# A change to a kernel

A Trainium2 kernel in Tile. Each change is traced through the code before it is run; then its result is given, and at the end why.

## The inputs

From the reference program:

~~~python
D_MODEL = 2048
BATCH = 1
SEQ = 256
DEPTH = 2
GRID_W = 64
CTX_LEN = 256
D_POOL = D_MODEL // 2
D_ATTN = D_MODEL // 2
D_MIX = D_POOL + D_ATTN
POOL_WINDOWS = (2, 4, 8, 16)
N_POOL_GROUPS = len(POOL_WINDOWS)
POOL_GROUP = D_POOL // N_POOL_GROUPS
DIFF_HEAD_DIM = 64
N_DIFF_HEADS = D_ATTN // (2 * DIFF_HEAD_DIM)
V_HEAD_DIM = 2 * DIFF_HEAD_DIM
ROPE_PAIRS = DIFF_HEAD_DIM // 4
ROPE_BASE = 10000.0
Q_BLOCK = 128
EPS = 1e-6
O_POOL_V = 0
O_POOL_G = O_POOL_V + D_POOL
O_Q = O_POOL_G + D_POOL
O_K = O_Q + D_ATTN
O_V = O_K + D_ATTN
O_ATTN_G = O_V + D_ATTN
D_IN = O_ATTN_G + D_ATTN
DEPTH_2 = 1
N_MEM = 256
RET_HEADS = 8
RET_QK_DIM = 128
RET_V_DIM = 256
D_RET_QK = RET_HEADS * RET_QK_DIM
D_RET_V = RET_HEADS * RET_V_DIM
RET_CHUNK = 128
RNN_WIDTH = D_MODEL
RNN_BLOCKS = 16
RNN_BLOCK = RNN_WIDTH // RNN_BLOCKS
RNN_CONV = 4
RG_C = 8.0
XA_HEADS = 4
XA_HEAD_DIM = D_MODEL // XA_HEADS
D_FF = 5632
FFN_CONV = 3
NORM_EPS = 1e-6
GN_EPS = 1e-5
MAX_POS_OFFSET = 1024
def setup_inputs(seed=0):
    out = dict(first_inputs(seed))
    for name, value in second_inputs(seed + 1).items():
        if name != "x":
            out[name + "_2"] = value
    return out
def setup_inputs(seed=0):
    import zlib
    import numpy as np
    out = dict(_drawn_inputs(seed))
    spreads = {}
    factors = {'norm_w': 3.715,
     'pool_scale': 5.678,
     'q_norm_w': 8.0,
     'k_norm_w': 8.0,
     'lambda_q1': 2.942,
     'lambda_q2': 2.676,
     'lambda_k2': 3.469,
     'subln_w': 20.636,
     'norm_mix_w_2': 8.0,
     'ret_gn_w_2': 54.577,
     'rnn_conv_b_2': 51.295,
     'rg_w_a_2': 2.829,
     'rg_b_a_2': 200.0,
     'rg_b_x_2': 64.0,
     'norm_xa_w_2': 37.03,
     'norm_mem_w_2': 36.611,
     'norm_ffn_w_2': 37.057,
     'ffn_conv_b_2': 64.0,
     'final_norm_w_2': 20.086}
    for name, (base, spread) in spreads.items():
        noise = np.random.default_rng([zlib.crc32(name.encode()), seed]).standard_normal(out[name].shape)
        drawn = base * np.exp(spread * noise) if base else spread * noise
        out[name] = __import__('jax').numpy.asarray(drawn.astype(out[name].dtype))
    for name, factor in factors.items():
        out[name] = (out[name] * factor).astype(out[name].dtype)
    return out
~~~

## The kernel

This version passes the check below. Parts that the changes do not touch are left out, as marked.

~~~python
import math
from collections import deque
from contextlib import ExitStack
import numpy as np
import concourse.bass as bass
import concourse.tile as tile
from concourse import mybir
F32 = mybir.dt.float32
F32R = mybir.dt.float32r
I32 = mybir.dt.int32
AF = mybir.ActivationFunctionType
ALU = mybir.AluOpType
PSUM = bass.MemoryType.PSUM
DRAM = bass.MemoryType.DRAM
P = 128
D = 2048
KT = D // P
T = 256
EPS = 1e-6
GN_EPS = 1e-5
RG_C = 8.0
D_FF = 5632
O_POOL_V, O_POOL_G, O_Q, O_K, O_V, O_G = 0, 1024, 2048, 3072, 4096, 5120
POOL_WINDOWS = (2, 4, 8, 16)
RSQRT_MAGIC = 0x5F3759DF
ROUND_MAGIC = 12582912.0
XA_SCALE = 512 ** -0.5
def shape_constants():
    c = {}
    c["c_ident"] = np.eye(P, dtype=np.float32)
    c["c_ones"] = np.ones((P, P), np.float32)
    sel = np.zeros((P, 2), np.float32)
    for g in range(4):
# ... lines 34 to 39 left out
    row, col = (t // 64).astype(f32), (t % 64).astype(f32)
    ar, ac = row[:, None] * inv, col[:, None] * inv
    cs = np.concatenate([np.cos(ar), np.cos(ar), np.cos(ac), np.cos(ac)], 1)
    sn = np.concatenate([-np.sin(ar), np.sin(ar), -np.sin(ac), np.sin(ac)], 1)
    c["c_rope"] = np.stack([cs, sn], 0).astype(f32).reshape(2, 2, P, 64)
    edge = np.zeros((4, 2, 8), np.float32)
    for g, w in enumerate(POOL_WINDOWS):
        h = w // 2
        for i in range(h):
            edge[g, 0, i] = 1.0 / (i + h)
            edge[g, 1, i] = 1.0 / min(w, h + (h - i))
    c["c_edge"] = edge.reshape(64)
    m = np.arange(P)[:, None]
    n = np.arange(2 * P)[None, :]
    dec = np.zeros((8, P, 2 * P), np.float32)
    for h in range(8):
        gamma = 1.0 - 2.0 ** (-5.0 - h)
        dec[h] = np.where(n >= m, gamma ** np.maximum(n - m, 0).astype(np.float64) * P ** -0.5, 0.0)
    c["c_decay"] = dec
    c["c_invf"] = f32(10000.0) ** (-np.arange(0, 64, dtype=f32) * f32(2.0) / f32(P))
    return c
class Side:
    def __init__(self):
        self.q = deque()
    def add(self, gen):
        self.q.append(gen)
    def pump(self, n=1):
        while n > 0 and self.q:
            try:
                next(self.q[0])
                n -= 1
            except StopIteration:
                self.q.popleft()
    def drain(self, gen=None):
        while self.q and (gen is None or gen in self.q):
            self.pump(1)
def build(nc, tc, I, out, stop=None, probe=None):
    with ExitStack() as ctx:
        _build(ctx, nc, tc, I, out, stop, probe)
def _build(ctx, nc, tc, I, out, stop, probe):
    pe, dve, act, pool, sp = nc.tensor, nc.vector, nc.scalar, nc.gpsimd, nc.sync
    NST, NW = 6, 5
    PRI_E = 300
    cst = ctx.enter_context(tc.tile_pool(name="cst", bufs=1))
    wst = ctx.enter_context(tc.tile_pool(name="wst", bufs=NST))
    wsp = ctx.enter_context(tc.tile_pool(name="wsp", bufs=NW))
    blkp = ctx.enter_context(tc.tile_pool(name="blk", bufs=24))
    s2p = ctx.enter_context(tc.tile_pool(name="s2", bufs=11))
    smp = ctx.enter_context(tc.tile_pool(name="sm", bufs=32))
    accp = ctx.enter_context(tc.tile_pool(name="acc", bufs=4, space=PSUM))
    psp = ctx.enter_context(tc.tile_pool(name="ps", bufs=2, space=PSUM))
    tpp = ctx.enter_context(tc.tile_pool(name="tp", bufs=2, space=PSUM))
    drp = ctx.enter_context(tc.tile_pool(name="dr", bufs=1, space=DRAM))
    def blk(shape, dt=F32):
        return blkp.tile(list(shape), dt, tag="blk", name="blk")
    def s2(shape, dt=F32):
        return s2p.tile(list(shape), dt, tag="s2", name="s2")
    def sm(n):
        if n <= 8:
            return smp.tile([P, n], F32, tag="sm", name="sm")
        return smp.tile([P, n], F32, tag="sml", name="sml", bufs=6)
    def acc(shape=(P, 512)):
        return accp.tile(list(shape), F32, tag="acc", name="acc")
    def ps(shape=(P, 512)):
        return psp.tile(list(shape), F32, tag="ps", name="ps")
    def tp(shape=(P, 512)):
        return tpp.tile(list(shape), F32, tag="tp", name="tp")
    def const(shape, name, dt=F32):
        return cst.tile(list(shape), dt, tag=name, name=name)
    def dram(shape, name):
        return drp.tile(list(shape), F32, tag=name, name=name)
    def mm(o, l, r, start, stop):
        pe.matmul(o, l, r, start=start, stop=stop, skip_group_check=True)
    def tt(o, a, b, op, eng=dve):
        eng.tensor_tensor(out=o, in0=a, in1=b, op=op)
    def stt(o, a, s, b, op0, op1, eng=dve):
        eng.scalar_tensor_tensor(out=o, in0=a, scalar=s, in1=b, op0=op0, op1=op1)
    def ts(o, a, s1, op0, s2_=None, op1=None, eng=dve):
        if op1 is None:
            eng.tensor_scalar(out=o, in0=a, scalar1=s1, scalar2=None, op0=op0)
        else:
            eng.tensor_scalar(out=o, in0=a, scalar1=s1, scalar2=s2_, op0=op0, op1=op1)
    def actf(o, a, f, **kw):
        act.activation(out=o, in_=a, func=f, **kw)
    MUL, ADD, SUB = ALU.mult, ALU.add, ALU.subtract
    def flat2(t):
        names = "abcd"[:len(t.shape) - 1]
        return t.rearrange(f"p {' '.join(names)} -> p ({' '.join(names)})")
    def bc(ap, axis, n):
        u = ap.unsqueeze(axis)
        shape = list(u.shape)
        shape[axis] = n
        return u.to_broadcast(shape)
    def rstd(ss, k, inv_n, eps):
        v, y, t = sm(k), sm(k), sm(k)
        ts(v, ss, inv_n, MUL, eps, ADD)
        ts(y.bitcast(I32), v.bitcast(I32), 1, ALU.logical_shift_right)
        ts(y.bitcast(I32), y.bitcast(I32), -1, MUL, RSQRT_MAGIC, ADD)
        for _ in range(3):
            tt(t, y, y, MUL)
            stt(t, t, -0.5, v, MUL, MUL)
            stt(y, t, 1.5, y, ADD, MUL)
        return y
    units = []
    def w_loads(w, rows, cols):
        n0, res = 0, []
        for c0, n in cols:
            res.append((n0, n, w[rows[0]:rows[1], c0:c0 + n].rearrange("(k p) n -> p k n", p=P)))
            n0 += n
        return res
    def plan_w(key, w, cols, groups=range(4)):
        for u, g in enumerate(groups):
            units.append(("w", (key, u), w_loads(w, (g * 512, (g + 1) * 512), cols)))
    def plan_ada(l, i):
        c, g = divmod(i, 4)
        units.append(("a", ("ada", l, i), w_loads(I["w_ada"][l], (g * 512, (g + 1) * 512), [(c * 512, 512)])))
    class Stream:
        def __init__(self):
            self.pos = self.loaded = self.splitted = 0
            self.st, self.w = {}, {}
        def _loads(self):
            while self.loaded < 2 * len(units):
                j = self.loaded - NST
                if j >= 0 and not (j < self.pos or (units[j // 2][0] == "w" and j < self.splitted)):
                    break
                t = wst.tile([P, 2, 512], F32, tag="st", name="st")
                i, h = divmod(self.loaded, 2)
                for n0, n, src in units[i][2]:
                    sp.dma_start(t[:, :, n0:n0 + n], src[:, 2 * h:2 * h + 2])
                self.st[self.loaded] = t
                self.loaded += 1
        def prefetch(self):
            self._loads()
        def _ahead(self):
            while self.splitted < self.loaded:
                j = self.splitted
                if units[j // 2][0] == "w":
                    if len(self.w) == NW:
                        break
                    st = self.st.pop(j)
                    hi = wsp.tile([P, 2, 512], F32R, tag="hi", name="hi")
                    lo = wsp.tile([P, 2, 512], F32R, tag="lo", name="lo")
                    act.copy(hi, st)
                    tt(lo, st, hi.bitcast(F32), SUB)
                    self.w[j] = (hi, lo)
                self.splitted += 1
                self._loads()
        def half(self, key, h):
            j = self.pos
            assert j % 2 == h and units[j // 2][1] == key, (units[j // 2][1], key)
            self._loads()
            self._ahead()
            self.pos += 1
            return self.st.pop(j) if units[j // 2][0] == "a" else self.w.pop(j)
    W = Stream()
    side = Side()
    heads = Side()
    N_FIRST = 6
    L0_ada = [(0, i) for i in range(32, 48)] + [(1, i) for i in range(48)]
    def plan():
        for i in range(N_FIRST):
            plan_ada(0, i)
        for i in range(28):
            c, u = divmod(i, 4)
            g = c % 4
            nm = "xa_w_k_2" if c < 4 else "xa_w_v_2"
            units.append(("w", ((nm, g), u), w_loads(I[nm][0], (u * 512, (u + 1) * 512), [(g * 512, 512)])))
            if i + N_FIRST < 32:
                plan_ada(0, i + N_FIRST)
        for l in range(2):
            a = len(units)
            for hp in range(4):
                plan_w(("qk", l, hp), I["w_in"][l], [(O_Q + hp * 256, 256), (O_K + hp * 256, 256)])
                plan_w(("vg", l, hp), I["w_in"][l], [(O_V + hp * 256, 256), (O_G + hp * 256, 256)])
            for g in range(4):
                plan_w(("pool", l, g), I["w_in"][l], [(O_POOL_V + g * 256, 256), (O_POOL_G + g * 256, 256)])
            for c in range(4):
                plan_w(("wout", l, c), I["w_out"][l], [(c * 512, 512)], (2, 3, 0, 1))
            if l == 0:
                ws = units[a:]
                del units[a:]
                for w, (al, ai) in zip(ws, L0_ada):
                    units.append(w)
                    plan_ada(al, ai)
                plan_w(("xa_w_v_2", 3), I["xa_w_v_2"][0], [(3 * 512, 512)])
        w2 = I["w_in_2"][0]
        for p_ in range(4):
            plan_w(("rqk", p_), w2, [(p_ * 256, 256), (1024 + p_ * 256, 256)])
            plan_w(("rv", p_), w2, [(2048 + p_ * 512, 512)])
            plan_w(("rg", p_), w2, [(4096 + p_ * 512, 512)])
        for c in range(4):
            plan_w(("xr", c), w2, [(6144 + c * 512, 512)])
            plan_w(("yr", c), w2, [(8192 + c * 512, 512)])
            plan_w(("ga", c), w2, [(10240 + c * 512, 512)])
            plan_w(("pret", c), I["w_proj_ret_2"][0], [(c * 512, 512)])
        for c in range(4):
            plan_w(("gb", c), w2, [(12288 + c * 512, 512)])
            plan_w(("prnn", c), I["w_proj_rnn_2"][0], [(c * 512, 512)])
        for c in range(4):
            plan_w(("mix", c), I["w_mix_out_2"][0], [(c * 512, 512)])
        for c in range(4):
            plan_w(("xq", c), I["xa_w_q_2"][0], [(c * 512, 512)])
        for c in range(4):
            plan_w(("xo", c), I["xa_w_o_2"][0], [(c * 512, 512)])
        for h0, h1 in FFN_HALVES:
            for j in range(h0 // 2, h1 // 2):
                plan_w(("up", j), I["ffn_w_up_2"][0], [(j * 256, 256), (D_FF + j * 256, 256)])
            for c in range(4):
                plan_w(("down", h0, c), I["ffn_w_down_2"][0], [(c * 512, 512)], range(h0 // 4, h1 // 4))
    FFN_HALVES = ((0, 24), (24, 44))
    plan()
    def gemm(key, nu, outs, acts, kts, hook):
        for u in range(nu):
            first, last = u == 0, u == nu - 1
            for h in range(2):
                whi, wlo = W.half((key, u), h)
                for mode, o, tk, wc, fb in outs:
                    for j in range(2):
                        ah, al = acts(kts[4 * u + 2 * h + j])
                        ah, al = ah[:, tk], al[:, tk]
                        wh, wl = whi[:, j, wc], wlo[:, j, wc]
                        if mode == "A":
                            seq = ((ah, wh), (ah, wl), (al, wh))
                        else:
                            seq = ((wh, ah), (wh, al), (wl, ah))
                        e = h + j
                        for n, (l, r) in enumerate(seq):
                            mm(o, l, r, first and e == 0 and n == 0 and fb, last and e == 2 and n == 2)
                hook(u, h)
    sl = slice
    def outs_B(banks, tk, wcol0=0, n=None):
        res, i = [], 0
        for b in banks:
            for j in range(b.shape[1]):
                res.append(("B", b[:, j], tk, sl(wcol0 + i * P, wcol0 + (i + 1) * P), j == 0))
                i += 1
        return res
    XALL = sl(0, T)
    ident = const([P, P], "ident")
    identr = const([P, P], "identr", F32R)
    ones = const([P, P], "ones")
    selt = const([P, 2], "sel")
    edge = const([P, 64], "edge")
    sp.dma_start(ident, I["c_ident"])
    act.copy(identr, ident)
    cs = const([P, 2 * KT + 30], "cs")
    pool.memset(cs, 0.0)
    vrows = [
        ("c", I["c"].rearrange("o (k p) -> (o k) p", p=P)),
        ("c_ctx", I["c_ctx"].rearrange("(k p) -> k p", p=P)),
        ("norm_mem", I["norm_mem_w_2"].rearrange("o (k p) -> (o k) p", p=P)),
        ("gn", I["ret_gn_w_2"].rearrange("o (k p) -> (o k) p", p=P)),
        ("norm_w", I["norm_w"].rearrange("l (k p) -> (l k) p", p=P)),
        ("b_ada", I["b_ada"].rearrange("l (k p) -> (l k) p", p=P)),
        ("pool_scale", I["pool_scale"].rearrange("l (k p) -> (l k) p", p=P)),
        ("subln", I["subln_w"]),
# ... lines 296 to 310 left out
    ngr = (tot + P - 1) // P
    vcol = const([P, ngr * P], "vcol")
    def vc(nm, i, n=1):
        return vcol[:, voff[nm] + i:voff[nm] + i + n]
    def load_rows(g, vr):
        pos = 0
        for nm, ap in vrows:
            r, n = 0, ap.shape[0]
            while r < n:
                o = pos % P
                k = min(n - r, P - o)
                if pos // P == g:
                    (pool if g else (sp if nm in ("c", "c_ctx") else act)).dma_start(vr[o:o + k], ap[r:r + k])
                pos += k
                r += k
    def load_vectors():
        for g in range(ngr):
            rows = min(P, tot - g * P)
            if g:
                vr = s2([P, P])
                load_rows(g, vr)
            else:
                vr = vr0
            t = tp([P, P])
            pe.transpose(t[:, :rows], vr[:rows], ident[:rows, :rows])
            act.copy(vcol[:, g * P:g * P + rows], t[:, :rows])
            yield
    mods = [const([P, 48, 2], f"mod{l}") for l in range(2)]
    Acoef = [const([P, KT, 2], f"Ac{l}") for l in range(2)]
    ada_acc = {}
    def ada_unit(l, i):
        c, g = divmod(i, 4)
        st = [W.half(("ada", l, i), h) for h in range(2)]
        b = tp()
        for j in range(4):
            k = 2 * (4 * g + j)
            mm(b[32 * j:32 * j + 32], cs[:, k:k + 32], st[j // 2][:, j % 2], True, True)
        if g == 0:
            ada_acc[0] = s2([P, 512])
            act.copy(ada_acc[0], b)
        else:
            tt(ada_acc[0], ada_acc[0], b, ADD)
        if g == 3:
            side.add(ada_fin(l, c, ada_acc[0]))
    def ada_fin(l, c, a):
        yield
        b = tp([P, 4, 2])
        for n in range(4):
            mm(b[:, n], a[:, n * P:(n + 1) * P], selt, True, True)
        tt(mods[l][:, 4 * c:4 * c + 4], b, bc(vc("b_ada", 48 * l + 4 * c, 4), 2, 2), ADD)
        if c in (4, 5, 6, 7):
            k = 4 * (c - 4)
            stt(Acoef[l][:, k:k + 4], mods[l][:, 4 * c:4 * c + 4], 1.0,
                bc(vc("norm_w", 16 * l + k, 4), 2, 2), ADD, MUL)
    def bcast_free(r, nt, dst):
        dg = s2([P, nt, P])
        for t in range(nt):
            ts(dg[:, t], ident, r[:, t:t + 1], MUL)
        b = tp([P, nt * P])
        for t in range(nt):
            mm(b[:, t * P:(t + 1) * P], ones, dg[:, t], True, True)
        act.copy(dst, b)
    def token_sums(ssacc, nt):
        b = tp([P, nt])
        for t in range(nt):
            mm(b[:, t:t + 1], ssacc[:, t * P:(t + 1) * P], ones[:, 0:1], True, True)
        return b
    XT = dram([KT // 2, P, 2, 512], "XT")
    KTD = dram([KT // 2, P, 2, T], "KTD")
    VD = dram([2, P, D], "VD")
    MEMD = dram([KT // 2, P, 2, T], "MEMD")
    def token_loads(srcs, half):
        res = []
        for s in srcs:
            t = blk([P, 1024])
            act.dma_start(t, s[:, half * 1024:(half + 1) * 1024])
            res.append(t)
        return res
    def tok_tiles(a):
        return [a[0, t * P:(t + 1) * P] for t in range(2)]
    mem_acts = [None] * 8
    rbm = const([P, 512], "rb")
    vr0 = s2([P, P])
    load_rows(0, vr0)
    W.prefetch()
    mem_tok = [token_loads(tok_tiles(I["mem_2"]), i) for i in range(2)]
    def mem_prep():
        h = mem_tok
        ss = sm(4)
        junk = blk([P, 1024])
        for t in range(2):
            for i in range(2):
                actf(junk, h[i][t], AF.Square, accum_out=ss[:, 2 * t + i:2 * t + i + 1])
        s_ = sm(2)
        tt(s_, ss[:, 0::2], ss[:, 1::2], ADD)
        r = rstd(s_, 2, 1.0 / D, EPS)
        rb = rbm[:, 0:T]
        bcast_free(r, 2, rb)
        for k2 in range(8):
            b = tp([P, 2, T])
            for j in range(2):
                k = 2 * k2 + j
                for t in range(2):
                    pe.transpose(b[:, j, t * P:(t + 1) * P], h[k // 8][t][:, (k % 8) * P:(k % 8 + 1) * P], ident)
            u = s2([P, 2, T])
            a = blk([P, 2, 2, T], F32R)
            for j in range(2):
                stt(u[:, j], b[:, j], vc("norm_mem", 2 * k2 + j), rb, MUL, MUL)
            act.copy(a[:, :, 0], u)
            tt(a[:, :, 1], u, a[:, :, 0].bitcast(F32), SUB)
            pool.dma_start(MEMD[k2], u)
            mem_acts[k2] = a
    def pair_acts(lst):
        return lambda k: (lst[k // 2][:, k % 2, 0], lst[k // 2][:, k % 2, 1])
    xT = [None] * 8
    def x_prep():
        srcs = tok_tiles(I["ctx"]) + tok_tiles(I["x"])
        ss = sm(8)
        for half in range(2):
            h = token_loads(srcs, half)
            for t in range(4):
                junk = s2([P, 512])
                junk2 = s2([P, 512])
                s_ = sm(2)
                actf(junk, h[t][:, :512], AF.Square, accum_out=s_[:, 0:1])
                actf(junk2, h[t][:, 512:], AF.Square, accum_out=s_[:, 1:2])
                tt(ss[:, 4 * half + t:4 * half + t + 1], s_[:, 0:1], s_[:, 1:2], ADD)
                if t % 2:
                    yield
            for k2 in range(4):
                o = blk([P, 2, 512])
                for j in range(2):
                    k = 2 * k2 + j
                    b = tp()
                    for t in range(4):
                        pe.transpose(b[:, t * P:(t + 1) * P], h[t][:, k * P:(k + 1) * P], ident)
                    act.copy(o[:, j], b)
                xT[4 * half + k2] = o
                yield
        s_ = sm(4)
        tt(s_, ss[:, 0:4], ss[:, 4:8], ADD)
        r = rstd(s_, 4, 1.0 / D, EPS)
        yield
        bcast_free(r, 4, rbm)
    def startup():
        vecs = load_vectors()
        next(vecs)
        act.dma_start(ones, I["c_ones"])
        act.dma_start(selt, I["c_sel"])
        for j, nm in enumerate(("c", "c_ctx")):
            actf(cs[:, j:2 * KT:2], vc(nm, 0, KT), AF.Silu)
        for i in range(N_FIRST):
            ada_unit(0, i)
        mem_prep()
        side.add(vecs)
        side.add(x_prep())
        i = [N_FIRST]
        def hook(u, h):
            side.pump(1)
            if h:
                if i[0] < 32:
                    ada_unit(0, i[0])
                    i[0] += 1
                if i[0] == 20:
                    side.drain()
                    layer_tables(0)
        am = pair_acts(mem_acts)
        for g in range(4):
            banks = [acc((P, 2, T)) for _ in range(2)]
            gemm(("xa_w_k_2", g), 4, outs_B(banks, XALL), am, range(KT), hook)
            for t, b in enumerate(banks):
                o = s2([P, 2, T])
                act.copy(o, b)
                pool.dma_start(KTD[2 * g + t], o)
        for g in range(3):
            mem_v(g, am, hook)
    def mem_v(g, am, hook):
        banks = [acc() for _ in range(2)]
        outs = [("A", banks[t], sl(t * P, (t + 1) * P), sl(0, 512), True) for t in range(2)]
        gemm(("xa_w_v_2", g), 4, outs, am, range(KT), hook)
        for t, b in enumerate(banks):
            o = s2([P, 512])
            act.copy(o, b)
            pool.dma_start(VD[t, :, g * 512:(g + 1) * 512], o)
    def mem_reload(k2):
        u = s2([P, 2, T])
        pool.dma_start(u, MEMD[k2])
        a = blk([P, 2, 2, T], F32R)
        act.copy(a[:, :, 0], u)
        tt(a[:, :, 1], u, a[:, :, 0].bitcast(F32), SUB)
        mem_acts[k2] = a
    lamt = const([P, 2], "lam")
    CW = const([P, 2, 2, 64], "CW")
    SW = const([P, 2, 2, 64], "SW")
    WQK = const([P, 2, 64], "WQK")
    subl = const([P, 2], "subl")
    eng_edge = act
    act.dma_start(edge, I["c_edge"].partition_broadcast(P))
    def lam_init(l):
        return 0.8 - 0.6 * math.exp(-0.3 * l)
    def layer_tables(l):
        lv = s2([P, 4, 64])
        for i, nm in enumerate(("lambda_q1", "lambda_k1", "lambda_q2", "lambda_k2")):
            act.dma_start(lv[:, i], I[nm][l].partition_broadcast(P))
        act.dma_start(WQK[:, 0], I["q_norm_w"][l].partition_broadcast(P))
        act.dma_start(WQK[:, 1], I["k_norm_w"][l].partition_broadcast(P))
        rt = s2([P, 2, 2, 64])
        for i in range(2):
            act.dma_start(rt[:, i], I["c_rope"][i].rearrange("t p d -> p t d"))
        pr = s2([P, 2, 64])
        tt(pr, lv[:, 0::2], lv[:, 1::2], MUL)
        e = sm(4)
        dve.tensor_reduce(out=e[:, 0:2], in_=pr, op=ADD, axis=mybir.AxisListType.X)
        actf(e[:, 2:4], e[:, 0:2], AF.Exp)
        tt(e[:, 0:1], e[:, 3:4], e[:, 2:3], SUB)
        ts(lamt[:, l:l + 1], e[:, 0:1], -lam_init(l), ADD)
        ts(subl[:, l:l + 1], vc("subln", l), 1.0 - lam_init(l), MUL)
        for tx in range(2):
            tt(CW[:, tx], bc(rt[:, 0, tx], 1, 2), WQK, MUL)
            sv = SW[:, tx].rearrange("p q (e s i) -> p q e s i", e=2, s=2)
            wv = WQK.rearrange("p q (e s i) -> p q e s i", e=2, s=2)
# ... lines 532 to 535 left out
    def seg(j):
        return sl(0, T) if j == 1 else sl(T, 2 * T)
    def make_h(l, k, xk):
        u = s2([P, 512])
        a = blk([P, 2, 512], F32R)
        for j in (1, 0):
            s_ = seg(j)
            B = mods[l][:, k, j:j + 1]
            stt(u[:, s_], xk[:, s_], Acoef[l][:, k, j:j + 1], rbm[:, s_], MUL, MUL)
            actf(a[:, 0, s_], u[:, s_], AF.Identity, bias=B)
            stt(a[:, 1, s_], u[:, s_], B, a[:, 0, s_].bitcast(F32), ADD, SUB)
        return a
    class Layer:
        pass
    def layer(l, hT):
        full = l == 0
        M = dram([KT, P, 512], "M0") if full else dram([KT // 2, P, 2, T], "M1")
# ... lines 553 to 555 left out
        def hook(u, h):
            if full and h:
                ada_unit(*L0_ada[nada[0]])
                nada[0] += 1
            heads.pump(1)
            side.pump(1)
        tg = sl(0, 512) if full else sl(T, 512)
        KTS = list(range(KT))
        def qk_chunk(hp):
            outs, banks = [], {}
            if full:
                for t in range(4):
                    banks[t] = acc()
                    outs.append(("A", banks[t], tok[t], sl(0, 512), True))
            else:
                for t in (2, 3):
                    banks[t] = acc()
                    outs.append(("A", banks[t], tok[t], sl(0, 512), True))
                b = acc()
                for t in (0, 1):
# ... lines 576 to 578 left out
            order = (0, 1, 2, 3) if full else (2, 3, 0, 1)
            raw, ss = {}, sm(32)
            if not full:
                pool.memset(ss, 1.0)
            for t in order:
                w = 512 if full or t >= 2 else T
                g = w // 64
                raw[t] = s2p.tile([P, w], F32, tag="raw", name="raw", bufs=4)
                with tc.high_priority(offset=PRI_E):
                    act.copy(raw[t], banks[t])
                    actf(banks[t], banks[t], AF.Square)
                    dve.tensor_reduce(out=ss[:, 8 * t:8 * t + g], in_=banks[t].rearrange("p (g d) -> p g d", d=64),
                                      op=ADD, axis=mybir.AxisListType.X)
            return qk_post(hp, raw, ss, order)
        qS, kS, kL, vS, gS = {}, {}, {}, {}, {}
        def qk_post(hp, raw, ss, order):
            r = rstd(ss, 32, 1.0 / 64, EPS)
            qS[hp] = [blk([P, 2, 512], F32R) for _ in range(2)]
            kS[hp] = [blk([P, 2, 512], F32R) for _ in range(2)]
            kL[hp] = blk([P, 2, 512], F32R)
            yield
            for t in order:
# ... lines 601 to 604 left out
                a3 = a.rearrange("p (g d) -> p g d", d=64)
                tt(a3, a3, bc(r[:, 8 * t:8 * t + g], 2, 64), MUL)
                if t >= 2:
                    t2 = s2([P, 512])
                    for q in range(2):
                        h4 = [x[:, 256 * q:256 * q + 256].rearrange("p (h e s i) -> p h e s i", h=4, e=2, s=2)
                              for x in (a, t2)]
                        c4 = SW[:, t - 2, q].rearrange("p (e s i) -> p e s i", e=2, s=2)
                        for s_ in range(2):
                            tt(h4[1][:, :, :, s_], h4[0][:, :, :, 1 - s_], bc(c4[:, :, s_], 1, 4), MUL)
                    av = a.rearrange("p (q h d) -> p q h d", q=2, d=64)
                    tt(av, av, bc(CW[:, t - 2], 2, 4), MUL)
                    tt(a, a, t2, ADD)
                else:
                    av = a.rearrange("p (q h d) -> p q h d", q=nq, d=64)
                    tt(av, av, bc(WQK[:, 2 - nq:2], 2, 4), MUL)
                yield
                hn = a.rearrange("p (q h n d) -> p q h n d", q=nq, h=2, n=2)
                ak = hn[:, nq - 1]
                ks = s2([P, 2, 2, 2, 64], F32R)
                act.copy(ks, bc(ak, 3, 2))
                kl = s2([P, 2, 2, 64], F32R)
                tt(kl, ak, ks[:, :, :, 0].bitcast(F32), SUB)
                if nq == 2:
                    qs = s2([P, 2, 4, 64], F32R)
                    act.copy(qs[:, :, 0::3], hn[:, 0])
                    tt(qs[:, :, 1:3], hn[:, 0], qs[:, :, 0::3].bitcast(F32), SUB)
                yield
                for src, dst in ((qs, qS[hp]), (ks, kS[hp])) if nq == 2 else ((ks, kS[hp]),):
                    b = tp([P, 2, 2, P])
                    for i in range(4):
                        pe.transpose(b[:, i // 2, i % 2].bitcast(F32R),
                                     flat2(src)[:, i * P:(i + 1) * P], identr)
                    for hh in range(2):
                        (act.copy if dst is qS[hp] else dve.tensor_copy)(dst[hh][:, :, tok[t]], b[:, hh])
                b = tp([P, 2, P])
                for i in range(2):
                    pe.transpose(b[:, i].bitcast(F32R), flat2(kl)[:, i * P:(i + 1) * P], identr)
                act.copy(kL[hp][:, :, tok[t]], b)
                yield
        def vg_chunk(hp):
            vb = [acc((P, 2, T)) for _ in range(2)]
            outs = []
            for t in range(4):
                outs.append(("A", vb[t // 2][:, t % 2], tok[t], sl(0, T), t % 2 == 0))
            if full:
                gb = [acc((P, 1, 512)) for _ in range(2)]
            else:
                gb = [acc((P, 2, T))]
            outs += outs_B(gb, tg, T)
            gemm(("vg", l, hp), 4, outs, ha, KTS, hook)
            v = blk([P, 4, T])
            g = blk([P, 2, 512 if full else T])
            with tc.high_priority(offset=PRI_E):
                for t in range(2):
                    act.copy(v[:, 2 * t:2 * t + 2], vb[t])
                if full:
                    for i in range(2):
                        actf(g[:, i], gb[i][:, 0], AF.Silu)
                else:
                    actf(g, gb[0], AF.Silu)
            vS[hp], gS[hp] = v, g
        def merged_out(k, src):
            if full:
                pool.dma_start(M[k], src)
            else:
                pool.dma_start(M[k // 2, :, k % 2], src)
        def attn(hp):
            qts = (0, 1, 2, 3) if full else (2, 3)
            nq = len(qts)
            jobs = [(hh, i) for hh in range(2) for i in range(nq)]
            stt_ = {}
            def S(hh, i):
                qt = qts[i]
                nk = T if qt < 2 else 512
                p = []
                mx, sums = sm(2), sm(2)
                for n in range(2):
                    b = ps()
                    r_ = sl(64 * n, 64 * n + 64)
                    mm(b[:, :nk], qS[hp][hh][:, n, tok[qt]], kS[hp][hh][:, n, 0:nk], True, False)
                    mm(b[:, :nk], qS[hp][hh][r_, n, tok[qt]], kL[hp][r_, hh, 0:nk], False, True)
                    dve.tensor_reduce(out=mx[:, n:n + 1], in_=b[:, :nk], op=ALU.max, axis=mybir.AxisListType.X)
                    p.append(b)
                nb = sm(2)
                ts(nb, mx, -0.125, MUL)
                e = []
                for n in range(2):
                    x_ = s2([P, nk])
                    actf(x_, p[n][:, :nk], AF.Exp, scale=0.125, bias=nb[:, n:n + 1], accum_out=sums[:, n:n + 1])
                    e.append(x_)
                rs, c1 = sm(2), sm(1)
                dve.reciprocal(out=rs, in_=sums)
                tt(c1, rs[:, 1:2], lamt[:, l:l + 1], MUL)
                ts(e[1], e[1], c1, MUL)
                stt(e[0], e[0], rs[:, 0:1], e[1], MUL, ADD)
                stt_[hh, i] = (e[0], nk // P)
            def Tr(hh, i):
                a, nk = stt_[hh, i]
                b = tp([P, nk, P])
                for k in range(nk):
                    pe.transpose(b[:, k], a[:, k * P:(k + 1) * P], ident)
                aT = s2([P, nk, P])
                act.copy(aT, b)
                stt_[hh, i] = (aT, nk)
            o4, so = {}, {}
            def AV(hh, i):
                aT, nk = stt_.pop((hh, i))
                if i == 0:
                    o4[hh], so[hh] = s2([P, nq, P]), sm(nq)
                b = tp([P, P])
                for k in range(nk):
                    mm(b, aT[:, k], vS[hp][:, k, hh * P:(hh + 1) * P], k == 0, k == nk - 1)
                dve.tensor_copy(o4[hh][:, i], b)
                actf(b, b, AF.Square, accum_out=so[hh][:, i:i + 1])
            def fin1(hh):
                r = rstd(so[hh], nq, 1.0 / P, EPS)
                tt(o4[hh], o4[hh], bc(r, 2, P), MUL)
            def fin2(hh):
                b = tp([P, nq * P])
                for i in range(nq):
                    pe.transpose(b[:, i * P:(i + 1) * P], o4[hh][:, i], ident)
                m = s2([P, nq * P])
                stt(m, b, subl[:, l:l + 1], gS[hp][:, hh], MUL, MUL)
                merged_out(8 + 2 * hp + hh, m)
# ... lines 730 to 833 left out
        def last_hook(u, h):
            hook(u, h)
            if h and u < 3:
                heads.drain()
                side.drain()
                msplit(order[u])
# ... lines 840 to 846 left out
        def late():
            msplit(order[3])
            yield
# ... lines 850 to 857 left out
    def out_proj(l, ma, hook, lt):
# ... lines 859 to 861 left out
        for c in range(4):
            if full:
                banks = [acc((P, 1, 512)) for _ in range(4)]
            else:
                banks = [acc((P, 2, T)) for _ in range(2)]
            src = [s2([P, 2, T]) for _ in range(0 if full else 2)]
            for i, t in enumerate(src):
                pool.dma_start(t, R[0][2 * c + i])
            def hk(u, h):
                hook(u, h)
                if u == 2 and h:
                    side.drain(lt)
                if full and c == 3 and h and u < 2:
                    for k2 in range(4 * u, 4 * u + 4):
                        mem_reload(k2)
            gemm(("wout", l, c), 4, outs_B(banks, sl(0, 512) if full else XALL), lambda k: ma[k], kts, hk)
            if full:
                for i, b in enumerate(banks):
                    k = 4 * c + i
                    if i % 2 == 0:
                        xn = blk([P, 2, 512])
                        res.append(xn)
                        xo = blk([P, 2, 512])
                        pool.dma_start(xo, XT[k // 2])
                    for j in (1, 0):
                        stt(xn[:, i % 2, seg(j)], b[:, 0, seg(j)], mods[l][:, 32 + k, j:j + 1],
                            xo[:, i % 2, seg(j)], MUL, ADD)
                    square_sum(xn[:, i % 2], k == 0)
                    if i % 2:
                        pool.dma_start(R[0][k // 2], xn[:, :, T:])
            else:
                resid_evac(c, banks, src, [mods[l][:, 32 + 4 * c + i, 0:1] for i in range(4)], 1, "norm_mix", res)
        return res
    ssacc = const([P, 512], "ssacc")
    def square_sum(x, first):
        if first:
            actf(ssacc, x, AF.Square)
        else:
            q = s2([P, 512])
            actf(q, x, AF.Square)
            tt(ssacc, ssacc, q, ADD, pool)
    def resid_evac(c, banks, src, gates, dst, nw, acts):
        for i, b in enumerate(banks):
            pair = 2 * c + i
            xn = s2([P, 2, T])
            if gates is None:
                tt(xn, b, src[i], ADD)
            else:
                for j in range(2):
                    stt(xn[:, j], b[:, j], gates[2 * i + j], src[i][:, j], MUL, ADD)
            a = blk([P, 2, 2, T], F32R)
            for j in range(2):
                w = vc(nw, 2 * pair + j)
                actf(a[:, j, 0], xn[:, j], AF.Identity, scale=w)
                stt(a[:, j, 1], xn[:, j], w, a[:, j, 0].bitcast(F32), MUL, SUB)
            pool.dma_start(R[dst][pair], xn)
            square_sum(xn.rearrange("p a b -> p (a b)"), pair == 0)
            acts.append(a)
    rcol = const([P, 2], "rcol")
    def norm_gen():
        s_ = s2([P, T])
        tt(s_, ssacc[:, 0:T], ssacc[:, T:], ADD)
        yield
        r = rstd(token_sums(s_, 2), 2, 1.0 / D, EPS)
        dve.tensor_copy(rcol, r)
        yield
        bcast_free(rcol, 2, rbm[:, 0:T])
        yield
    startup()
    side.drain()
    hT = {}
    R = [dram([KT // 2, P, 2, T], f"R{i}") for i in range(4)]
    for k in range(KT):
        hT[k] = make_h(0, k, xT[k // 2][:, k % 2])
    for k in range(KT // 2):
        pool.dma_start(XT[k], xT[k])
    if stop == "h0":
        for k in range(KT):
            sp.dma_start(probe[k], hT[k].bitcast(F32))
        return
    res = layer(0, hT)
    if stop == "merged0":
        return
    if stop == "x0":
        for k in range(KT // 2):
            sp.dma_start(probe[k], res[k])
        return
    side.drain()
    def x_rstd():
        r = rstd(token_sums(ssacc, 4), 4, 1.0 / D, EPS)
        yield
        bcast_free(r, 4, rbm)
    side.add(x_rstd())
    mem_v(3, pair_acts(mem_acts), lambda u, h: side.pump(1))
    for k in range(KT):
        hT[k] = make_h(1, k, res[k // 2][:, k % 2])
    if stop == "h1":
        for k in range(KT):
            sp.dma_start(probe[k], hT[k].bitcast(F32))
        return
# ... lines 962 to 964 left out
    if stop == "x1":
        for k in range(KT // 2):
            t = s2([P, 2, T])
            pool.dma_start(t, R[1][k])
            sp.dma_start(probe[k], t)
        return
    def hook_s(u, h):
        side.pump(1)
    hact = pair_acts(hw)
    rb = rbm[:, 0:T]
    KTS = range(KT)
    def evac_rb(banks, dst):
        for i, b in enumerate(banks):
            tt(dst[:, 2 * i:2 * i + 2], b, bc(rb, 1, 2), MUL)
    def rotary_tables(dst):
        pi_ = smp.tile([P, 2], I32, tag="posi", name="posi", bufs=1)
        act.dma_start(pi_, I["positions_2"][0].rearrange("(t p) -> p t", p=P))
        pf = sm(2)
        dve.tensor_copy(pf, pi_)
        fr = s2([P, 64])
        act.dma_start(fr, I["c_invf"].partition_broadcast(P))
        ang, k, kh, m = (s2([P, 2, 64]) for _ in range(4))
        for t in range(2):
            ts(ang[:, t], fr, pf[:, t:t + 1], MUL)
        ts(k, ang, 1.0 / (2 * math.pi), MUL, ROUND_MAGIC, ADD)
        ts(k, k, ROUND_MAGIC, SUB)
        ts(kh, k, 1.0 / 4096, MUL, ROUND_MAGIC, ADD)
        ts(kh, kh, ROUND_MAGIC, SUB, 4096.0, MUL)
        tt(k, k, kh, SUB)
        rest = 2 * math.pi
        for n in range(3):
            c = math.ldexp(round(math.ldexp(rest, 9 + 12 * n)), -9 - 12 * n) if n < 2 else rest
            rest -= c
            stt(ang, kh, -c, ang, MUL, ADD)
            stt(ang, k, -c, ang, MUL, ADD)
        lim = 3.1415925
        ts(ang, ang, lim, ALU.min, -lim, ALU.max)
        sn = s2([P, 2, 64])
        actf(sn, ang, AF.Sin)
        ts(ang, ang, math.pi / 2, ADD)
        ts(m, ang, math.pi, ALU.is_gt, -2 * math.pi, MUL)
        tt(ang, ang, m, ADD)
        ts(ang, ang, lim, ALU.min, -lim, ALU.max)
        co = s2([P, 2, 64])
        actf(co, ang, AF.Sin)
# ... lines 1010 to 1024 left out
        def hk(u, h):
            side.pump(1)
            if p_ == 0 and u == 2:
                side.drain(ng)
# ... lines 1029 to 1105 left out
    def split(a, o):
        act.copy(a[:, :, 0], o)
        tt(a[:, :, 1], o, a[:, :, 0].bitcast(F32), SUB)
# ... lines 1109 to 1116 left out
    def lru_table():
        lam = vc("lam", 0, KT)
        z, d, q, a_ = (smp.tile([P, KT], F32, tag=f"lt{i}", name="lt", bufs=1) for i in range(4))
        ts(z, lam, -1.0, MUL)
        tt(a_, z, lam, ALU.max)
        actf(q, a_, AF.Exp, scale=-1.0)
# ... lines 1123 to 1135 left out
    RN = dram([KT // 2, P, 2, T], "RN")
    MT = dram([KT // 2, P, 2, T], "MT")
# ... lines 1138 to 1187 left out
        actf(a2, a2, AF.Sqrt, scale=-1.0)
# ... lines 1189 to 1221 left out
    def rnn_split(ks):
        for k in ks:
            t = s2([P, 2, T])
            pool.dma_start(t, RN[k])
            a = blk([P, 2, 2, T], F32R)
            split(a, t)
            rnn_acts.append(a)
            yield
# ... lines 1230 to 1243 left out
    if stop == "mg":
        for k in range(8):
            sp.dma_start(probe[k], mg[k].bitcast(F32))
        return
    def resid_gemm(key, acts, src, dst, nw, out_acts, after=None):
        for c in range(4):
            xin = [s2([P, 2, T]) for _ in range(2)]
            for i, t in enumerate(xin):
                pool.dma_start(t, R[src][2 * c + i])
            banks = [acc((P, 2, T)) for _ in range(2)]
            gemm((key, c), 4, outs_B(banks, XALL), acts, KTS, hook_s)
            resid_evac(c, banks, xin, None, dst, nw, out_acts)
            if after:
                after(c)
# ... lines 1258 to 1275 left out
        def hk(u, h):
            side.pump(1)
            if hd == 0 and u == 2:
                side.drain(ng)
# ... lines 1280 to 1350 left out
        def hk(u, h):
            side.pump(1)
            if j == 0 and u == 2:
                side.drain(ng)
# ... lines 1355 to 1402 left out
    s_ = sm(2)
# ... lines 1404 to 1412 left out
_INS = [
# ... lines 1414 to 1420 left out
def kernel(**inputs):
# ... lines 1422 to 1427 left out
    for name, a in given.items():
        arrays[f"in_{name}_dram"] = a
        I[name] = nc.dram_tensor(f"in_{name}_dram", a.shape, mybir.dt.from_np(a.dtype), kind="ExternalInput").ap()
    o = nc.dram_tensor("out_0_dram", (1, T, D), F32, kind="ExternalOutput").ap()
# ... lines 1432 to 1436 left out
~~~

## The check

Each version is built for the chip and then run in the instruction-level simulator with its race detector on. The run must end, and the outputs must be finite and agree with the reference within bounds. A version can fail by a data race, a semaphore race, a deadlock, NaN or inf, wrong values, a read of memory that it has not written, or a refusal by the build. The simulator fills memory that was never written with NaN and refuses most reads of bytes that still belong to an earlier tile. Tile gives a tile its slot at its first write; tiles of one tag take their slots in the order in which the code first writes them, while other ready work may be reordered; a deadlock over slots is found when the kernel is built.

## Change 1, to the kernel above

~~~diff
--- before.py
+++ after.py
@@ -79,12 +79,13 @@
 def _build(ctx, nc, tc, I, out, stop, probe):
     pe, dve, act, pool, sp = nc.tensor, nc.vector, nc.scalar, nc.gpsimd, nc.sync
     NST, NW = 6, 5
+    ADA_BUFS = 3
     PRI_E = 300
     cst = ctx.enter_context(tc.tile_pool(name="cst", bufs=1))
     wst = ctx.enter_context(tc.tile_pool(name="wst", bufs=NST))
     wsp = ctx.enter_context(tc.tile_pool(name="wsp", bufs=NW))
     blkp = ctx.enter_context(tc.tile_pool(name="blk", bufs=24))
-    s2p = ctx.enter_context(tc.tile_pool(name="s2", bufs=11))
+    s2p = ctx.enter_context(tc.tile_pool(name="s2", bufs=8))
     smp = ctx.enter_context(tc.tile_pool(name="sm", bufs=32))
     accp = ctx.enter_context(tc.tile_pool(name="acc", bufs=4, space=PSUM))
     psp = ctx.enter_context(tc.tile_pool(name="ps", bufs=2, space=PSUM))
@@ -194,8 +195,13 @@
     W = Stream()
     side = Side()
     heads = Side()
-    N_FIRST = 6
-    L0_ada = [(0, i) for i in range(32, 48)] + [(1, i) for i in range(48)]
+    N_FIRST = 4
+    PE_CH = ((0, 8), (0, 9), (0, 10), (0, 11), (1, 0), (1, 1), (1, 2), (1, 3))
+    DVE_CH = ((1, 8), (1, 9), (1, 10), (1, 11), (1, 4), (1, 5), (1, 6), (1, 7))
+    L0_ada = []
+    for pc, dc in zip(PE_CH, DVE_CH):
+        for u in range(4):
+            L0_ada += [(pc[0], 4 * pc[1] + u), (dc[0], 4 * dc[1] + u)]
     def plan():
         for i in range(N_FIRST):
             plan_ada(0, i)
@@ -341,12 +347,26 @@
     def ada_unit(l, i):
         c, g = divmod(i, 4)
         st = [W.half(("ada", l, i), h) for h in range(2)]
+        if (l, c) in DVE_CH:
+            nj = 1 if l == 1 and c >= 8 else 2
+            if g == 0:
+                ada_acc[1] = [s2p.tile([P, 512], F32, tag="ada", name="ada", bufs=ADA_BUFS) for _ in range(nj)]
+            for j in range(4):
+                for n, t in enumerate(ada_acc[1]):
+                    w, sc = st[j // 2][:, j % 2], cs[:, 2 * (4 * g + j) + n:2 * (4 * g + j) + n + 1]
+                    if g == 0 and j == 0:
+                        ts(t, w, sc, MUL)
+                    else:
+                        stt(t, w, sc, t, MUL, ADD)
+            if g == 3:
+                side.add(ada_fin(l, c, ada_acc[1]))
+            return
         b = tp()
         for j in range(4):
             k = 2 * (4 * g + j)
             mm(b[32 * j:32 * j + 32], cs[:, k:k + 32], st[j // 2][:, j % 2], True, True)
         if g == 0:
-            ada_acc[0] = s2([P, 512])
+            ada_acc[0] = s2p.tile([P, 512], F32, tag="ada", name="ada", bufs=ADA_BUFS)
             act.copy(ada_acc[0], b)
         else:
             tt(ada_acc[0], ada_acc[0], b, ADD)
@@ -355,9 +375,16 @@
     def ada_fin(l, c, a):
         yield
         b = tp([P, 4, 2])
-        for n in range(4):
-            mm(b[:, n], a[:, n * P:(n + 1) * P], selt, True, True)
-        tt(mods[l][:, 4 * c:4 * c + 4], b, bc(vc("b_ada", 48 * l + 4 * c, 4), 2, 2), ADD)
+        nj = 2
+        if isinstance(a, list):
+            nj = len(a)
+            for n in range(4):
+                for j, t in enumerate(a):
+                    mm(b[:, n, j:j + 1], t[:, n * P:(n + 1) * P], ones[:, 0:1], True, True)
+        else:
+            for n in range(4):
+                mm(b[:, n], a[:, n * P:(n + 1) * P], selt, True, True)
+        tt(mods[l][:, 4 * c:4 * c + 4, 0:nj], b[:, :, 0:nj], bc(vc("b_ada", 48 * l + 4 * c, 4), 2, nj), ADD)
         if c in (4, 5, 6, 7):
             k = 4 * (c - 4)
             stt(Acoef[l][:, k:k + 4], mods[l][:, 4 * c:4 * c + 4], 1.0,
@@ -390,22 +417,14 @@
         return [a[0, t * P:(t + 1) * P] for t in range(2)]
     mem_acts = [None] * 8
     rbm = const([P, 512], "rb")
+    rbk = const([P, T], "rbk")
+    rmem = const([P, 2], "rmem")
     vr0 = s2([P, P])
     load_rows(0, vr0)
     W.prefetch()
     mem_tok = [token_loads(tok_tiles(I["mem_2"]), i) for i in range(2)]
     def mem_prep():
         h = mem_tok
-        ss = sm(4)
-        junk = blk([P, 1024])
-        for t in range(2):
-            for i in range(2):
-                actf(junk, h[i][t], AF.Square, accum_out=ss[:, 2 * t + i:2 * t + i + 1])
-        s_ = sm(2)
-        tt(s_, ss[:, 0::2], ss[:, 1::2], ADD)
-        r = rstd(s_, 2, 1.0 / D, EPS)
-        rb = rbm[:, 0:T]
-        bcast_free(r, 2, rb)
         for k2 in range(8):
             b = tp([P, 2, T])
             for j in range(2):
@@ -415,11 +434,22 @@
             u = s2([P, 2, T])
             a = blk([P, 2, 2, T], F32R)
             for j in range(2):
-                stt(u[:, j], b[:, j], vc("norm_mem", 2 * k2 + j), rb, MUL, MUL)
+                w = vc("norm_mem", 2 * k2 + j)
+                actf(u[:, j], b[:, j], AF.Copy, scale=w)
             act.copy(a[:, :, 0], u)
             tt(a[:, :, 1], u, a[:, :, 0].bitcast(F32), SUB)
             pool.dma_start(MEMD[k2], u)
             mem_acts[k2] = a
+        ss = sm(4)
+        junk = blk([P, 1024])
+        for t in range(2):
+            for i in range(2):
+                actf(junk, h[i][t], AF.Square, accum_out=ss[:, 2 * t + i:2 * t + i + 1])
+        s_ = sm(2)
+        tt(s_, ss[:, 0::2], ss[:, 1::2], ADD)
+        r = rstd(s_, 2, 1.0 / D, EPS)
+        dve.tensor_copy(rmem, r)
+        bcast_free(r, 2, rbk)
     def pair_acts(lst):
         return lambda k: (lst[k // 2][:, k % 2, 0], lst[k // 2][:, k % 2, 1])
     xT = [None] * 8
@@ -480,7 +510,7 @@
             gemm(("xa_w_k_2", g), 4, outs_B(banks, XALL), am, range(KT), hook)
             for t, b in enumerate(banks):
                 o = s2([P, 2, T])
-                act.copy(o, b)
+                tt(o, b, bc(rbk, 1, 2), MUL)
                 pool.dma_start(KTD[2 * g + t], o)
         for g in range(3):
             mem_v(g, am, hook)
@@ -490,8 +520,9 @@
         gemm(("xa_w_v_2", g), 4, outs, am, range(KT), hook)
         for t, b in enumerate(banks):
             o = s2([P, 512])
-            act.copy(o, b)
-            pool.dma_start(VD[t, :, g * 512:(g + 1) * 512], o)
+            actf(o, b, AF.Copy, scale=rmem[:, t:t + 1])
+            last_dma[0] = pool.dma_start(VD[t, :, g * 512:(g + 1) * 512], o)
+    last_dma = [None]
     def mem_reload(k2):
         u = s2([P, 2, T])
         pool.dma_start(u, MEMD[k2])
@@ -933,8 +964,9 @@
     R = [dram([KT // 2, P, 2, T], f"R{i}") for i in range(4)]
     for k in range(KT):
         hT[k] = make_h(0, k, xT[k // 2][:, k % 2])
-    for k in range(KT // 2):
-        pool.dma_start(XT[k], xT[k])
+    with tc.issue_after(last_dma[0].ins):
+        for k in range(KT // 2):
+            pool.dma_start(XT[k], xT[k])
     if stop == "h0":
         for k in range(KT):
             sp.dma_start(probe[k], hT[k].bitcast(F32))
~~~

### Trace

1. The diff, hunk by hunk.
- Constants: `ADA_BUFS = 3`; pool `s2` goes from 11 to 8 slots.
- Plan: `N_FIRST` goes from 6 to 4. `L0_ada` now interleaves `PE_CH` and `DVE_CH`.
- `ada_unit`: a VectorE path with one or two accumulators, new tag `ada`. The PE accumulator moves to that tag.
- `ada_fin`: list form sums partitions with `ones`. Writes `mods[..., 0:nj]`.
- `mem_prep`: the norm moves behind the transposes, into new constants `rbk` and `rmem`. The split uses `AF.Copy` with a column scale.
- K evacuation multiplies by `rbk`; V evacuation scales by `rmem[:, t:t+1]` and records `last_dma`.
- The `XT` stores go inside `tc.issue_after(last_dma[0].ins)`.

2. Plan against consumption. Startup consumes ada 0..3 by `for i in range(N_FIRST)`. The loop `for i in range(28)` then plans ada i+4, so 4..31, one behind each w unit. The hook consumes one per `h == 1`: 16 units of K and 12 of V make 28, from i=4 to i=31. In layer 0, `ws` holds 16 qk, 16 vg, 16 pool and 16 wout units, 64; `L0_ada` holds 8 pairs × 4 × 2 = 64. `hook` walks the same list, so the assert in `half` holds.

3. Are modulation values traced before use? Layer 0's gates `mods[0][:, 32 + k]` are chunks (0,8..11), pairs 0 to 3, whose units end at 31; out_proj starts at unit 48, and `last_hook` drains `side` before that. `Acoef[1]` and the shifts come from (1,0..7), ending at unit 63, and `side.drain()` precedes `make_h(1, ...)`. Startup chunks 0..7 are drained before `make_h(0, ...)`.

4. Does nj=1 leave bytes unwritten that are read? It applies to (1,8..11), so `mods[1][:, 32:48, 1]` is never written. The only printed reader for layer 1 takes `mods[l][:, 32 + 4 * c + i, 0:1]`. `b[:, :, 0:nj]` reads only the written PSUM columns. `make_h` reads both columns only of chunks 0..7, where nj is 2.

5. Arithmetic of the VectorE path. `cs[:, 2 * (4 * g + j) + n]` is column n of k tile 4g+j; `st[j // 2][:, j % 2]` is that same tile. First trip g=0, j=0 writes with `ts`; the other 15 accumulate in place with `stt`. At the end each partition holds its share for 512 columns, and a matmul with `ones[:, 0:1]` sums over partitions. n=0 is c and n=1 is c_ctx, as `selt` separates them on the PE path. Each single matmul has start set: the Trainium skill's PSUM page says first_mm clears bits and not data, so earlier columns in the bank survive. The operands are SBUF fp32 starting at partition 0.

6. Ada slots at startup: can tile A4 starve? A0 finishes first in `side`, costing one pump for its yield. Then `vecs` costs V pumps (its row list is partly left out; the visible names and later uses suggest about six groups, V near 5), and x_prep costs 2×6+1=13. fin1's body is traced at pump 16+V, about 21. A1, A2, A3 fill three slots; A4 is first written at the thirteenth unit, after 26 pumps. So fin1 is already traced. Then `i[0] == 20` drains everything.

7. Ada slots in layer 0. Pairs 0..3 need two slots, pairs 4..7 need three. With an empty `side` queue, PE's u=3 adds its fin, the same hook pumps it to its yield, and the next pump runs the body, all before the next pair. If other generators are ahead, as pool_post may be (left out), the next pair's first write can be traced before the older fin. Would that close a cycle? Scheduling is not confined to trace order: a VectorE accumulator waiting for its slot holds two `st` tiles and leaves four. A PE accumulator waiting holds one of the two `tp` slots; only a second stuck `tp` tile, two units later, would block the fin's `tp`. Near the end, unit 46 adds the fin of pair 5's PE chunk and `last_hook` drains it at once; the VectorE fin of unit 47 is pumped that same hook and traced at the next pump, before unit 48's write if nothing was queued ahead of it. For wout, `side.drain(lt)` at u=2 empties what is ahead. The printed lines close no cycle; the pool phase rests on left-out lines.

8. `s2` with 8 slots. The long-lived `ada_acc` tiles leave this tag, at most about two at a time before. Printed users: layer_tables holds lv, rt, pr; mem_prep one u per trip; x_prep two junks; resid_evac src 2 plus next src 2, xn, q = 6. rotary_tables names fr, ang, k, kh, m, sn, co = 7, and fr dies after ang, kh after the reductions, so fewer are live. In attn one job holds e0 and e1, then aT, with up to two o4 and one m; the pipelining is left out, as are the rnn and FFN users. No printed line needs a ninth.

9. Space. Tag by tag: wst 24576, wsp 40960, blk 98304, s2 17408 (its largest tile is `[P, 2, T + 16]`), ada 6144, raw 8192, sm 1024, sml 768 = 197376 bytes. Visible constants with six vcol groups, rbk 1024 and rmem 32 come to about 14272, so about 211648 of about 208 KiB. The s2 cut of 6528 pays for the ada tag; net growth is 672. Left-out tags prevent a closed total, but nothing printed exceeds it.

10. Memory norm. K is linear in each token's factor: `bc(rbk, 1, 2)` gives [P,2,T] against a bank [P,2,T], tokens on the free axis. V has tokens on partitions: `rmem[:, t:t+1]` matches bank t. `rmem` and `rbk` are written in mem_prep, traced before the first gemm, and neither is rewritten, so the late `mem_v(3)` still finds `rmem`. `MEMD` is now unnormalised, and its only printed reader, mem_reload, feeds that same mem_v. `rbm` no longer gets the memory norm; x_prep writes all 512 columns before make_h. The junk tile makes 4+8+1=13 blk tiles of 24. Scale as a [P,1] pointer is an ordinary ACTIVATE operand by the Trainium skill's ScalarE page.

11. `issue_after`. `last_dma` is bound before `startup()` runs, and mem_v(2) sets it. The edge orders Pool XT stores behind an earlier Pool VD store. Could that VD store need something freed by XT? It needs o and PSUM from mem_v, whose blk operands exist already; the 16 hT tiles need mem_acts freed, and 16+8 xT = 24. No back edge. Data order between XT's store and its later load remains Tile's own dependency.

12. Weighing. Plan order, columns, first writes and scaling all close. The riskiest new access is the reuse of the three `ada` slots while a fin waits in `side`; the drains in `last_hook` and the pump in each hook close it on printed lines. What remains is a slot deadlock in left-out users of `s2` or in the pool phase, possible but not shown. The forecast is a pass.

Verdict before the run: it passes the check (chance of passing: 71 in 100).

### Result

The version passed the check.

## Why change 1 passed

A near version read memory that it had not written, or went out of bounds:

~~~text
RuntimeError: Attempt to read data for sbuf tensor Ac0_96 (id: 15) accessed memory that's uninitialized
~~~

From that version to this one (the hunks that bear on the fault; 8 others are left out):

~~~diff
--- before.py
+++ after.py
@@ -195,6 +196,11 @@
     side = Side()
     heads = Side()
-    N_FIRST = 2
-    L0_ada = [(0, i) for i in range(32, 48)] + [(1, i) for i in range(48)]
+    N_FIRST = 4
+    PE_CH = ((0, 8), (0, 9), (0, 10), (0, 11), (1, 0), (1, 1), (1, 2), (1, 3))
+    DVE_CH = ((1, 8), (1, 9), (1, 10), (1, 11), (1, 4), (1, 5), (1, 6), (1, 7))
+    L0_ada = []
+    for pc, dc in zip(PE_CH, DVE_CH):
+        for u in range(4):
+            L0_ada += [(pc[0], 4 * pc[1] + u), (dc[0], 4 * dc[1] + u)]
     def plan():
         for i in range(N_FIRST):
~~~

The easiest place to break is the count of modulation units planned during startup. `for i in range(28)` plans `plan_ada(0, i + N_FIRST)`, one behind each K or V weight unit, and the startup hook runs `ada_unit(0, i[0])` once per unit. Startup therefore covers units 0 to `N_FIRST + 27`, capped at 31 by `if i + N_FIRST < 32` in the plan and `if i[0] < 32` in the hook. Layer 0's chunks 0 to 7 need units 0 to 31, since `L0_ada` resumes at chunk (0, 8). `N_FIRST = 4` gives 4 + 28 = 32: exact, with no slack.

The near version had `N_FIRST = 2` and reached only unit 29. Units 30 and 31 were neither planned nor run, so plan and consumption agreed and the assert in `half` stayed silent. Chunk 7 never reached `g == 3`, its `ada_fin` was never queued, and `Acoef[0][:, 12:16]` stayed unwritten. No drain helps a generator that was never added. The message names `Ac0_96`; the read is likely `Acoef[l][:, k, j:j + 1]` in `make_h(0, k, ...)` from k = 12. Among the differing lines, the constant explains this.

The deciding rule comes from the code's counts; the uninitialized read comes from the message. The second constraint, that `Acoef[0]` is complete before `make_h`, is kept by `side.drain()` after `startup()`.

On a chip. No chip run of this version is shown, and a pass in the simulator leaves that open.

The trace in hindsight. The forecast was right. Step 2 decided it: units 4 to 31 over 28 weight units. It closes the near version's fault, though step 12 named the `ada` slots as riskiest instead.

Step 12 is false in "close it on printed lines": `last_hook` is printed, but the gemm that takes it is not, and step 7 itself says the pool phase "rests on left-out lines".

The recounted numbers hold: 64 weight and 64 ada units, 15 accumulations, 13 and 24 `blk` tiles, 197376 bytes, growth 672. Step 8 is false in "at most about two at a time before": before the change, A1's fin also waited behind the 13 yields of `x_prep`, so A1, A2 and A3 were all held in `s2` when A3 was first written, after 14 pumps. Step 6's V near 5 and step 9's six `vcol` groups were guesses; steps 3, 7 and 8 also leaned on left-out lines. The pass settles, for this build, the doubts about `ada` and `s2` slots and space.

To carry over. When a change alters how many units of a series run before a fixed-length interleaving loop, add both counts and compare with the last unit whose result is read next. A plan and a consumer that stop short together trip no order assert.
